# A change to a kernel

A Trainium2 kernel in raw Bass. Each change is traced through the code before it is run; then its result is given, and at the end why.

## The inputs

From the reference program:

~~~python
D_MODEL = 1024
BATCH = 1
SEQ = 1024
DEPTH = 1
A_HEADS = 4
A_QK_DIM = 64
A_WIDTH = A_HEADS * 2 * A_QK_DIM
Q_BLOCK = 128
N_BUCKETS = 32
MAX_DISTANCE = 128
B_HEADS = 4
B_HEAD_DIM = 64
B_WIDTH = B_HEADS * B_HEAD_DIM
B_DECAY_LORA = 64
B_AAA_LORA = 64
B_GATE_LORA = 128
B_LNX_EPS = 64e-5
C_GROUPS = 4
C_GROUP_DIM = 64
C_WIDTH = C_GROUPS * C_GROUP_DIM
CHUNK = 128
A_COLS = 3 * A_WIDTH
B_COLS = 3 * B_WIDTH + B_DECAY_LORA + B_AAA_LORA + B_GATE_LORA
C_COLS = 2 * C_WIDTH
IN_COLS = A_COLS + B_COLS + C_COLS
MIX_WIDTH = A_WIDTH + B_WIDTH + C_WIDTH
N_EXPERTS = 64
TOP_K = 8
N_GROUPS = 8
TOPK_GROUPS = 4
EXPERTS_PER_GROUP = N_EXPERTS // N_GROUPS
D_EXPERT = 256
D_SHARED = 256
ROUTED_SCALE = 2.5
EXPERT_BLOCK = 256
RMS_EPS = 1e-6
kernel_name = 'hybrid_diffattn_rwkv7_gmlp_moe_block'
~~~

The reference program's inputs, by name, type and shape:

~~~text
x: float32 [1, 1024, 1024]
c: float32 [1, 1024]
w_ada: float32 [1, 1024, 6144]
b_ada: float32 [1, 6144]
norm_pre_mix: float32 [1, 1024]
norm_post_mix: float32 [1, 1024]
norm_pre_ffn: float32 [1, 1024]
norm_post_ffn: float32 [1, 1024]
w_in: float32 [1, 1024, 3072]
w_out: float32 [1, 1024, 1024]
rel_bias_table: float32 [32, 4]
diff_lambda: float32 [1, 4, 64]
diff_subln: float32 [1, 128]
rwkv_mu: float32 [1, 1024]
rwkv_w0: float32 [1, 256]
rwkv_w2: float32 [1, 64, 256]
rwkv_a0: float32 [1, 256]
rwkv_a2: float32 [1, 64, 256]
rwkv_g2: float32 [1, 128, 256]
rwkv_k_k: float32 [1, 256]
rwkv_k_a: float32 [1, 256]
rwkv_r_k: float32 [1, 4, 64]
rwkv_lnx_g: float32 [1, 256]
rwkv_lnx_b: float32 [1, 256]
gmlp_ln_g: float32 [1, 256]
gmlp_ln_b: float32 [1, 256]
gmlp_w_s: float32 [1, 4, 128, 128]
gmlp_b_s: float32 [1, 4, 128]
router_w: float32 [1, 1024, 64]
router_bias: float32 [1, 64]
exp_w1: float32 [1, 64, 1024, 256]
exp_w3: float32 [1, 64, 1024, 256]
exp_w2: float32 [1, 64, 256, 1024]
shared_w1: float32 [1, 1024, 256]
shared_w3: float32 [1, 1024, 256]
shared_w2: float32 [1, 256, 1024]
~~~

## The kernel

This version passes the check below. Parts that the changes do not touch are left out, as marked.

~~~python
import concourse.bass as bass
from concourse import mybir
from contextlib import ExitStack
import math
import numpy as np
F32 = mybir.dt.float32
F32R = mybir.dt.float32r
ALU = mybir.AluOpType
ACT = mybir.ActivationFunctionType
AX = mybir.AxisListType
P = 128
D = 1024
S = 1024
NT = S // P
KC = D // P
BANK = 512
# ... lines 17 to 31 left out
class Steps:
    def __init__(self, eng, sem):
        self.eng, self.sem, self.n = eng, sem, 0
    def then(self, ins):
        self.n += 1
        ins.then_inc(self.sem, 1)
        self.eng.wait_ge(self.sem, self.n)
    def restart(self):
        self.eng.sem_inc(self.sem, 1)
        self.eng.sem_clear(self.sem)
        self.n = 0
def project(nc, io, dr, keep):
    COLS = [A_COLS + B_COLS, A_COLS, A_COLS + BANK, 2 * AW, 0, AW]
    Z, PB0, PB1, V, Q, K = range(6)
    UNITS = 8
    RING = 6
    HALF = 2 * D
    GELU_AT = lambda t: 5 + 4 * t
    ADA_AT = [u for u in range(5, 6 * UNITS) if u % 5 in (0, 2, 4)][:2 * KC]
    with ExitStack() as ctx:
        sb = lambda n, s, dt=F32: ctx.enter_context(nc.sbuf_tensor(n, s, dt))
        spent = keep["spent"]
        def sem(n):
            spent.append(ctx.enter_context(nc.semaphore(n)))
            return spent[-1]
        hT = [sb(f"hT_{n}", [P, KC, S], F32R) for n in ("high", "low")]
# ... lines 58 to 60 left out
        w_high = [sb(f"w_in_high{j}", [P, KC, BANK], F32R) for j in range(2)]
        w_low = [nc.alloc_sbuf_tensor_at(f"w_in_low{j}", [P, KC, BANK], F32R, offset=w_at + j * KC * BANK * 4) for j in range(2)]
        acc = [sb(f"ada_sum{j}", [P, HALF]) for j in range(2)]
# ... lines 64 to 72 left out
        bank = [ctx.enter_context(nc.psum_tensor(f"pbank{n}", [P, BANK], F32)) for n in range(8)]
# ... lines 74 to 81 left out
        ident, upper, eps = keep["ident"], keep["upper"], keep["eps"]
# ... lines 83 to 107 left out
        act_step, dve_step = sem("act_step"), sem("dve_step")
# ... lines 109 to 113 left out
        pieces = [slice(2 * i, 2 * i + 2) for i in range(4)]
# ... lines 115 to 200 left out
        def _(act):
# ... lines 202 to 205 left out
            def split(g, i):
                act.wait_ge(w_in[g % 2][i], g // 2 * 16 + 16)
                act.copy(w_high[g % 2][:, pieces[i], :], w_raw[g % 2][:, pieces[i], :]).then_inc(high_done, 1)
# ... lines 209 to 223 left out
            for b in range(2):
                for k in range(KC):
# ... lines 226 to 228 left out
                    at, col, add = h_bank(b, k), scale[:, k:k + 1], shift[:, k:k + 1]
# ... lines 230 to 265 left out
            for u in range(6 * UNITS):
# ... lines 267 to 272 left out
                t, at = divmod(u - GELU_AT(0), 4)
# ... lines 274 to 282 left out
        def _(dve):
            step = Steps(dve, dve_step)
            tt, ts, stt = dve.tensor_tensor, dve.tensor_scalar, dve.scalar_tensor_tensor
# ... lines 286 to 314 left out
            def low(g, i):
# ... lines 316 to 326 left out
            for j in range(2):
                half = slice(4 * j, 4 * j + 4)
# ... lines 329 to 390 left out
            for u in range(6 * UNITS):
# ... lines 392 to 396 left out
                t, at = divmod(u - GELU_AT(0), 4)
# ... lines 398 to 434 left out
        def _(pe):
# ... lines 436 to 439 left out
            def first_column_sums(part, ps):
                for n in range((part.stop - part.start) // P):
                    at = part.start + n * P
# ... lines 443 to 463 left out
            PASSES = ((0, 0), (0, 1), (1, 0))
# ... lines 465 to 485 left out
            for u in range(4, 6 * UNITS):
# ... lines 487 to 507 left out
                t, at = divmod(u + 1 - GELU_AT(0), 4)
# ... lines 509 to 535 left out
def attend(nc, io, dr, keep):
    with ExitStack() as ctx:
        sb = lambda n, s: ctx.enter_context(nc.sbuf_tensor(n, s, F32))
        cleared, keep["spent"] = keep["spent"], []
        spent = keep["spent"]
        def sem(n):
            spent.append(ctx.enter_context(nc.semaphore(n)))
            return spent[-1]
        ident, qT, kT, v, bias = keep["ident"], keep["qT"], keep["kT"], keep["v"], keep["bias"]
# ... lines 545 to 548 left out
        aT = [sb(f"attnT{b}", [P, (NT, NT // 2)[b], P]) for b in range(2)]
# ... lines 550 to 556 left out
        consts_in, lam_dot, lam_exp, dve_step, act_step = (sem(n) for n in (
# ... lines 558 to 624 left out
        def _(dve):
            step = Steps(dve, dve_step)
            tt, ts, stt = dve.tensor_tensor, dve.tensor_scalar, dve.scalar_tensor_tensor
# ... lines 628 to 711 left out
SUB = P // 2
# ... lines 713 to 737 left out
def rwkv(nc, io, dr, keep):
    HALF = math.exp(-0.5)
    with ExitStack() as ctx:
        sb = lambda n, s: ctx.enter_context(nc.sbuf_tensor(n, s, F32))
        cleared, keep["spent"] = keep["spent"], []
        spent = keep["spent"]
        def sem(n):
            spent.append(ctx.enter_context(nc.semaphore(n)))
            return spent[-1]
        bank = [ctx.enter_context(nc.psum_tensor(f"bank{n}", [P, BANK], F32)) for n in range(8)]
        ident = keep["ident"]
# ... lines 749 to 764 left out
        dve_step, act_step, pool_step, w_out_in, ready = (sem(n) for n in ("rwkv_dve_step", "rwkv_act_step", "rwkv_pool_step", "w_out_in", "rwkv_ready"))
# ... lines 766 to 772 left out
        ta_mm, taT_ready, U_mm, U_ready, state_mm, state_ready, Y_mm, y_copy, y_var, y_rstd, y_ready = (sem(n) for n in (
# ... lines 774 to 779 left out
        half = lambda h: slice(64 * (h % 2), 64 * (h % 2) + 64)
# ... lines 781 to 791 left out
        at_mm = lambda c, k, e: (c * 7 + k) * 2 + e + 1
# ... lines 793 to 989 left out
        def _(dve):
            step = Steps(dve, dve_step)
            tt, ts, stt = dve.tensor_tensor, dve.tensor_scalar, dve.scalar_tensor_tensor
# ... lines 993 to 1166 left out
        def _(pe):
# ... lines 1168 to 1286 left out
            def grams(c):
                w = chunk[c % 2]
                pe.wait_ge(opsT_ready, c + 1)
                for a in range(2):
                    for x in range(2):
                        at = (2 * a + x) * P
# ... lines 1293 to 1381 left out
E, F, TOP_K, NG, TOPK_GROUPS = 64, 256, 8, 8, 4
EG = E // NG
FC = F // P
ROUTED_SCALE = 2.5
BLOCKS = E + (S * TOP_K - E) // P
NB = BLOCKS + 6
SLOTS, PREFETCHED = 4, 2
# ... lines 1389 to 1394 stand in the diff
class RouteLane:
    def __init__(self, sb, bank, j):
        f = lambda n, *s: sb(f"{n}{j}", [P, *s])
        self.t0, self.t1, self.p0, self.p1 = bank[4 * j:4 * j + 4]
        self.ym, self.x, self.x2, self.h2, self.ysh = (f(n, D) for n in ("ymix_tile", "x_in", "x2_tile", "h2_tile", "y_shared"))
# ... lines 1400 to 1410 left out
        self.sg, self.acts, self.aT = f("sh_sig", F), f("sh_act", F), f("sh_actT", FC, P)
def norm_route_experts(nc, io, dr, keep, out):
    with ExitStack() as ctx:
        ends = {}
        def sb(n, s, dt=F32):
            made = ctx.enter_context(nc.sbuf_tensor(n, s, dt))
            ends[n] = nc.sbuf_base
# ... lines 1418 to 1424 stand in the diff
        ws13, ws2 = sb("shared_w13", [P, 2, KC, F]), sb("shared_w2", [P, FC, D])
        ws13_high = sb("shared_w13_high", [P, 2, KC, F], F32R)
        slot1_at = keep["parts_at"] + KC * D * 4
        post, scale, shift = (nc.alloc_sbuf_tensor_at(n, [P, D], F32, offset=slot1_at + j * D * 4) for j, n in enumerate(("post_scale", "scale2", "shift2")))
        e_bias = sb("router_bias", [P, E])
        ones, strict, before = sb("ones", [P, P]), sb("strict", [P, P]), sb("group_before", [P, NG, NG])
# ... lines 1431 to 1436 left out
        a.ym, b.ym, b.x, b.x2, b.h2, b.ysh = b.h2, b.ysh, b.ym, b.x, a.ym, b.x2
# ... lines 1438 to 1447 left out
        row_f, row, list_rows = sb("list_row_f", [P, 1]), sb("list_row", [P, 1], mybir.dt.int32), sb("list_rows", [P, P])
        ps_a, ps_b, ps_c = lane[0].t0, lane[0].t1, lane[1].t0
        lists_out, lists_in, W_out = [sem(f"lists_out{j}") for j in range(2)], sem("lists_prefilled"), [sem(f"weights_out{j}") for j in range(2)]
        consts_in, weights_in, zero_done, zero_out, dve_step, act_step = (sem(n) for n in (
            "r_consts_in", "r_weights_in", "r_zero_done", "r_zero_out", "r_dve_step", "r_act_step"))
        x_in, x2_out, h2_out = ([sem(f"{n}{j}") for j in range(2)] for n in ("r_x_in", "x2_out", "h2_out"))
        ym_in, acc_out, idx, idx_ready = keep["ym_in"], keep["acc_out"], keep["idx"], keep["idx_ready"]
        yT_high, yT_low, wo_high, wo_low, ws_high, ws_low, h2T_cast, h2T_low = (sem(n) for n in (
            "r_yT_high", "r_yT_low", "r_wo_high", "r_wo_low", "r_ws_high", "r_ws_low", "r_h2T_high", "r_h2T_low"))
        half_mm, yT_mm, proj_mm, up_mm, hT_mm, pos_mm, route_mm, aT_mm, down_mm = (sem(n) for n in (
# ... lines 1458 to 1462 left out
        sched_mm, sched_sums, sched_ends, row_ready, rows_in, rows_T, tab_done = (sem(n) for n in (
            "s_mm", "s_sums", "s_ends", "s_row_ready", "s_rows_in", "s_rows_T", "s_tab"))
# ... lines 1465 to 1471 stand in the diff
        kp = lambda x: x.rearrange("(k p) n -> p k n", p=P)
        rows = lambda t: slice(t * P, (t + 1) * P)
        nth = lambda t: 16 * (t // 2)
        y_parts = lambda t: yT_s[1] if t == 1 else yT_s[0]
        PASSES = ((0, 0), (0, 1), (1, 0))
        PIECES = [(which, slice(half * KC // 2, (half + 1) * KC // 2)) for which in range(2) for half in range(2)]
        block = ctx.enter_context(nc.Block())
        @block.sync
        def _(sp):
# ... lines 1481 to 1498 left out
            sp.dma_start(dr["h2"][S:S + P, 0:D], lane[0].ysh[:]).then_inc(zero_out, 16)
            sp.dma_start(dr["h2"][S:S + P, D:], lane[0].ysh[:, 0:E]).then_inc(zero_out, 16)
            sp.dma_start(dr["acc"][S:S + P, :], lane[0].ysh[:]).then_inc(zero_out, 16)
            sp.dma_start(dr["lists"], io["c_lists"]).then_inc(lists_in, 16)
            for r in range(-1, NT + 2):
# ... lines 1504 to 1514 left out
                if r + 1 < NT:
# ... lines 1516 to 1521 left out
                    sp.dma_start(dr["h2"][rows(t), 0:D], lane[t % 2].h2[:]).then_inc(h2_out[t % 2], 16)
# ... lines 1523 to 1525 left out
                if r >= 2:
                    t = r - 2
                    sp.wait_ge(ysh_done, 2 * t + 2)
                    sp.dma_start(dr["acc"][rows(t), :], lane[t % 2].ysh[:]).then_inc(acc_out[t % 2], 16)
# ... lines 1530 to 1536 left out
        def _(pool):
# ... lines 1538 to 1542 left out
            for t in range(NT):
                w = lane[t % 2]
                pool.wait_ge(pos_done, t + 1)
                for n in range(TOP_K):
                    pool.indirect_dma_start(flat, bass.IndirectOffsetOnAxis(ap=w.dest[:, n:n + 1], axis=0), ids[:, t:t + 1], None).then_inc(lists_out[t % 2], 16)
                pool.wait_ge(wt_done, t + 1)
                pool.dma_start(dr["h2"][rows(t), D:], w.wt[:]).then_inc(W_out[t % 2], 16)
# ... lines 1550 to 1552 left out
            pool.indirect_dma_start(list_rows[:], None, dr["lists"], bass.IndirectOffsetOnAxis(ap=row[:], axis=0)).then_inc(rows_in, 16)
            pool.wait_ge(proj_mm, NT)
            pool.wait_ge(hT_mm, NT)
            for j in range(2):
                pool.wait_ge(W_out[j], nth(NT))
                pool.wait_ge(h2_out[j], nth(NT))
# ... lines 1559 to 1565 stand in the diff
        def _(act):
            load_exp_and_ln(nc, act)
            step = Steps(act, act_step)
            eps = keep["eps"][:, 0:1]
            def y_cast(t):
                w, high = lane[t % 2], y_parts(t)[0]
                act.wait_ge(yT_mm, t + 1)
                act.copy(high[:, 0:4, :], k4(w.t0[:]))
                act.copy(high[:, 4:8, :], k4(w.t1[:])).then_inc(yT_high, 1)
# ... lines 1575 to 1578 left out
            def y_norm(t):
                w = lane[t % 2]
                act.wait_ge(proj_mm, t + 1)
                act.activation(w.sq[:, BANK:], w.p1[:], ACT.Square, accum_out=w.st[:, 1:2]).then_inc(sq_done, 1)
# ... lines 1583 to 1591 left out
            def h_copy(t):
                w = lane[t % 2]
                act.wait_ge(hT_mm, t + 1)
                if t >= 2:
                    act.wait_ge(up_mm, t - 1)
                act.copy(w.h2T[:, 0:4, :], k4(w.t0[:]))
                act.copy(w.h2T[:, 4:8, :], k4(w.t1[:])).then_inc(h2T_done, 1)
            def h_cast(t):
                act.wait_ge(h2T_done, t + 1)
                act.copy(h2T_s[t % 2][0][:], lane[t % 2].h2T[:]).then_inc(h2T_cast, 1)
# ... lines 1602 to 1670 left out
        def _(dve):
            step = Steps(dve, dve_step)
            tt, ts, stt = dve.tensor_tensor, dve.tensor_scalar, dve.scalar_tensor_tensor
# ... lines 1674 to 1742 left out
            def choose(t):
# ... lines 1744 to 1758 left out
                ts(w.sel[:], w.left[:], DROP, None, ALU.is_equal).then_inc(sel_done, 1)
            def weigh(t):
# ... lines 1761 to 1768 left out
                ts(w.wt[:], w.rw[:], w.ws[:, 2:3], ROUTED_SCALE, ALU.mult, ALU.mult).then_inc(wt_done, 1)
            def places(t):
# ... lines 1771 to 1778 left out
                ts(w.dest[:], w.top[:], -1.0, None, ALU.add).then_inc(pos_done, 1)
# ... lines 1780 to 1785 left out
            def block_ends():
                dve.wait_ge(sched_mm, 2)
                step.then(dve.tensor_copy(end[:], ps_b[0:E, 0:1]))
                ts(ind[:], iota_b[0:E, :], end[:], None, ALU.is_ge).then_inc(sched_ends, 1)
            def block_rows():
                dve.wait_ge(sched_mm, 3)
                step.then(stt(row_f[:], ps_b[:, 2 * E:2 * E + 1], float(LISTS), iota_c[:], ALU.mult, ALU.add))
# ... lines 1793 to 1811 stand in the diff
                    dve.wait_ge(stage["w_high"], n + 1)
                    tt(stage["w13_s"][0][1][:, which, k], stage["w13"][:, 0, which, k], stage["w13_s"][0][0][:, which, k],
                       ALU.subtract).then_inc(stage["w_low"], 1)
            y_rest(0)
            for k in range(KC):
                dve.wait_ge(wo_high, k + 1)
                tt(w_out_s[1][:, k, :], w_out[:, k, :], w_out_s[0][:, k, :], ALU.subtract).then_inc(wo_low, 1)
            y_rest(1)
            for r in range(-1, NT - 2):
# ... lines 1821 to 1840 left out
                if r == 0:
                    for n, (which, k) in enumerate(PIECES):
                        dve.wait_ge(ws_high, n + 1)
                        tt(ws13_s[1][:, which, k], ws13[:, which, k], ws13_s[0][:, which, k], ALU.subtract).then_inc(ws_low, 1)
# ... lines 1845 to 1891 left out
        def _(pe):
# ... lines 1893 to 1985 left out
            def down(t, halves=(0, 1)):
                w = lane[t % 2]
                pe.wait_ge(aT_done, t + 1)
                for n in halves:
                    for k in range(FC):
                        q = mm((w.p0, w.p1)[n][:], w.aT[:, k, :], ws2[:, k, n * BANK:(n + 1) * BANK], start=(k == 0), stop=(k == FC - 1))
                    q.then_inc(down_mm, 1)
# ... lines 1993 to 2023 left out
            mm(ps_a[0:E, 0:1], seen[:], ones[:, 0:1], start=True, stop=True).then_inc(sched_mm, 1)
            up(NT - 1, range(0, 4))
            pe.wait_ge(sched_sums, 1)
            mm(ps_b[0:E, 0:1], upper[0:E, 0:E], nblk[:], start=True, stop=True).then_inc(sched_mm, 1)
# ... lines 2028 to 2033 left out
            mm(ps_a[:, NB:2 * NB], slot_step[:], ind[:], start=True, stop=True).then_inc(sched_mm, 1)
            transpose_act(NT - 2)
            down(NT - 2)
            transpose_act(NT - 1)
            down(NT - 1)
            pe.wait_ge(rows_in, 16)
# ... lines 2040 to 2046 stand in the diff
    raw = keep["w_experts"]
    w13 = raw[:, :, 0:2 * KC * F].rearrange("p s (a k f) -> p s a k f", a=2, k=KC)
    w2 = raw[:, :, 2 * KC * F:].rearrange("p s (k d) -> p s k d", k=FC)
    def at(n, s, offset, dt=F32):
        return nc.alloc_sbuf_tensor_at(n, s, dt, offset=offset)
# ... lines 2052 to 2083 stand in the diff
                         "at_mm", "aT_ready", "dn_mm", "y_ready", "e_y_out", "e_y_free"))
    TURNS = (BLOCKS + 3) // 4
    post, x2 = keep["post2"], [keep["x2"][t // 4][:, t % 4, :] for t in range(NT)]
    acc_tile = [nc.alloc_sbuf_tensor_at(f"acc_tile{t}", [P, D], F32, offset=keep["acc_at"][t]) for t in range(NT)]
    acc_post = [nc.alloc_sbuf_tensor_at(f"acc_post{t}", [P, D], F32, offset=W_OUT_AT + t * D * 4) for t in range(NT)]
    squares = [nc.alloc_sbuf_tensor_at(f"acc_squares{n}", [P, D], F32, offset=half1 + n * D * 4) for n in range(2)]
# ... lines 2090 to 2103 stand in the diff
                before = (s - 1) % SLOTS
# ... lines 2105 to 2111 stand in the diff
            sp.sem_inc(w13_ready, 1)
        for s in range(SLOTS):
            load(s, s, 0, None)
        sp.wait_ge(tab_done, 1)
        with sp.Fori(1, E // SLOTS) as i:
            for s in range(SLOTS):
                load(i * SLOTS + s, s, i, i * SLOTS + s - SLOTS)
# ... lines 2119 to 2128 stand in the diff
            sp.dma_start(acc_tile[t][:], dr["acc"][t * P:(t + 1) * P, :]).then_inc(acc_in[t], 16)
        for t in range(NT):
            sp.wait_ge(sums, t + 1)
            sp.dma_start(out[0][t * P:(t + 1) * P, :], x2[t]).then_inc(outs, 16)
        sp.wait_ge(outs, 16 * NT)
    def gpsimd(pool):
        pool.wait_ge(tab_done, 1)
        nb = n_blocks(pool)
        pool.sem_inc(y_free, 3)
# ... lines 2138 to 2144 stand in the diff
        with pool.Fori(0, TURNS) as i:
            with pool.If(nb > i * 4):
                for j in range(4):
                    b = i * 4 + j
                    pool.wait_ge(x_mm, b + 1)
                    pool.wait_ge(xw_ready, b + 1)
                    gather(b + 4, j)
                    pool.wait_ge(y_ready, b + 2)
# ... lines 2153 to 2206 stand in the diff
        for t in range(NT):
            act.wait_ge(acc_in[t], 16)
            f_after.then(act.activation(squares[t % 2][:], acc_tile[t][:], ACT.Square, accum_out=f_st[:, t, 0:1]))
# ... lines 2210 to 2265 stand in the diff
            dve.wait_ge(acc_in[t], 16)
            dve.tensor_tensor(acc_post[t][:], acc_tile[t][:], post[:], ALU.mult).then_inc(posted, 1)
# ... lines 2268 to 2275 left out
    def tensor(pe):
        pe.wait_ge(tab_done, 1)
        nb = n_blocks(pe)
        pe.sem_inc(dn_mm, 1)
# ... lines 2280 to 2295 stand in the diff
        with pe.Fori(0, TURNS) as i:
            with pe.If(nb > i * 4):
                for j in range(4):
# ... lines 2299 to 2319 stand in the diff
    w13 = keep["w_experts"][:, s, 0:2 * KC * F].rearrange("p (a k f) -> p a k f", a=2, k=KC)
    for which, name in enumerate(("exp_w1", "exp_w3")):
        view = io[name][0].rearrange("e (p k) f -> e p k f", p=P)[bass.ds(e, 1)].squeeze(0)
        for half in range(2):
            k = slice(half * KC // 2, (half + 1) * KC // 2)
            eng.dma_start(w13[:, which, k], view[:, k, :]).then_inc(keep["w13_in"][s], 16)
def load_down(eng, io, keep, e, s):
    w2 = keep["w_experts"][:, s, 2 * KC * F:].rearrange("p (k d) -> p k d", k=FC)
    view = io["exp_w2"][0].rearrange("e (p k) d -> e p k d", p=P)[bass.ds(e, 1)].squeeze(0)
    for half in range(FC):
        eng.dma_start(w2[:, half], view[:, half, :]).then_inc(keep["w2_in"][s], 16)
# ... lines 2331 to 2335 left out
def constants():
# ... lines 2337 to 2341 left out
    lower, upper = s > t, s < t
    half = s // SUB == t // SUB
# ... lines 2344 to 2365 left out
        "c_halves": f(-math.exp(-0.5) * np.concatenate([s < SUB, s >= SUB], 1)),
    }
# ... lines 2368 to 2374 stand in the diff
            keep["bias"] = nc.alloc_sbuf_tensor_at("bias", [P, AH, 2 * P], F32, offset=BIAS_AT)
            project(nc, io, dr, keep)
            keep["rwkv_in"] = ctx.enter_context(nc.semaphore("rwkv_in"))
            at, keep["rwkv"] = RWKV_AT, {}
            for n, s in (("wa0", [P, 2 * BW]), ("k_k", [P, BW]), ("k_a", [P, BW]), ("r_k", [P, BW]), ("lnx_g", [P, BW]),
                         ("lnx_b", [P, BW]), ("wa2", [P, 2 * BW]), ("g2", [P, BW]), ("mask4", [P, 4, SUB]), ("masks", [P, 4, SUB]), ("cum_m", [P, P]),
                         ("halves_m", [P, 2])):
                keep["rwkv"][n] = nc.alloc_sbuf_tensor_at(n, s, F32, offset=at)
                at += 4 * math.prod(s[1:])
            keep["mixed"] = [nc.alloc_sbuf_tensor_at(f"p_mixed{j}", [P, B_COLS], F32, offset=MIXED_AT + j * B_COLS * 4) for j in range(NT)]
# ... lines 2385 to 2395 stand in the diff
            keep[n] = [ctx.enter_context(nc.semaphore(f"{n}{s}")) for s in range(SLOTS)]
        keep["w_out"] = nc.alloc_sbuf_tensor_at("w_out", [P, KC, D], F32, offset=W_OUT_AT)
# ... lines 2398 to 2410 stand in the diff
        'w_in', 'w_out', 'rel_bias_table', 'diff_lambda', 'diff_subln', 'rwkv_mu', 'rwkv_w0', 'rwkv_w2', 'rwkv_a0', 'rwkv_a2',
        'rwkv_g2', 'rwkv_k_k', 'rwkv_k_a', 'rwkv_r_k', 'rwkv_lnx_g', 'rwkv_lnx_b', 'gmlp_ln_g', 'gmlp_ln_b', 'gmlp_w_s', 'gmlp_b_s',
        'router_w', 'router_bias', 'exp_w1', 'exp_w3', 'exp_w2', 'shared_w1', 'shared_w3', 'shared_w2']
# ... lines 2414 to 2420 stand in the diff
        io[name] = nc.dram_tensor(f"in_{name}", a.shape, mybir.dt.from_np(a.dtype), kind="ExternalInput").ap()
    out = nc.dram_tensor("out_x", (1, S, D), F32, kind="ExternalOutput").ap()
    dr = {
        "rows": nc.dram_tensor("rows", (1, 6 * D), F32).ap(),
        "mixed": nc.dram_tensor("mixed", (S, B_COLS), F32).ap(),
        "bias_by_dist": nc.dram_tensor("bias_by_dist", (AH, P, 3 * P), F32).ap(),
        "x2": nc.dram_tensor("x2", (S, D), F32).ap(),
        "h2": nc.dram_tensor("h2", (S + P, D + E), F32).ap(),
        "lists": nc.dram_tensor("lists", (E * LISTS + 1, P), F32).ap(),
        "acc": nc.dram_tensor("acc", (S + P, D), F32).ap(),
        "ymix": nc.dram_tensor("ymix", (S, D), F32).ap(),
# ... lines 2432 to 2435 left out
~~~

## The check

Each version is built for the chip and then run in the instruction-level simulator with its race detector on. The run must end, and the outputs must be finite and agree with the reference within bounds. A version can fail by a data race, a semaphore race, a deadlock, NaN or inf, wrong values, a read of memory that it has not written, or a refusal by the build. The simulator fills memory that was never written with NaN and refuses most reads of bytes that still belong to an earlier tile.

## Change 1, to the kernel above

~~~diff
--- before.py
+++ after.py
@@ -1389,6 +1389,7 @@
 MIXED_AT = 111 * 1024
 YMIX_AT = 165536
 W_OUT_AT, RWKV_AT, BIAS_AT = 191 * 1024, 171 * 1024, 202 * 1024
+SLOTS_AT = 20640
 XG_AT = [118944, 118944 + 4352, 165536, 165536 + 4352]
 LISTS = S // P
 DROP = -3.0e38
@@ -1418,7 +1419,8 @@
             return made
         sem = lambda n: ctx.enter_context(nc.semaphore(n))
         cleared = keep["spent"]
-        bank = [ctx.enter_context(nc.psum_tensor(f"rbank{n}", [P, BANK], F32)) for n in range(8)]
+        banks = ctx.enter_context(nc.psum_tensor("rbank", [P, 8, BANK], F32))
+        bank = [banks[:, n, :] for n in range(8)]
         ident, upper, w_out, seen, tab, lists = (keep[n] for n in ("ident", "upper", "w_out", "seen", "tab", "list_ids"))
         h2T_high = [sb("h2T_high0", [P, KC, P], F32R)]
         w_r = sb("router_w", [P, KC, E])
@@ -1465,7 +1467,7 @@
         wt_done, first_in = sem("r_weights"), sem("s_first_in")
         first = sb("first_list", [P, 1])
         w13_in, xg_in = keep["w13_in"], keep["xg_in"]
-        keep["x2_out"], keep["tab_done"], keep["rbank"] = x2_out, tab_done, bank
+        keep["x2_out"], keep["tab_done"], keep["rbank"] = x2_out, tab_done, banks
         stage = experts(nc, io, dr, keep, out, ctx)
         k4 = lambda x: x.rearrange("p (k n) -> p k n", k=4)
         row_of = lambda n: dr["rows"][:, n * D:(n + 1) * D].partition_broadcast(P)
@@ -1559,7 +1561,7 @@
                 pool.wait_ge(x2_out[j], nth(NT))
             for n in range(4):
                 pool.wait_ge(idx_ready, n + 1)
-                pool.indirect_dma_start(keep["xg"][n][:], None, dr["h2"], bass.IndirectOffsetOnAxis(ap=idx[n][:], axis=0),
+                pool.indirect_dma_start(keep["xg"][n][:], None, dr["h2"], bass.IndirectOffsetOnAxis(ap=idx[n][:, 1:2], axis=0),
                                          bounds_check=S - 1, oob_is_err=False).then_inc(xg_in[n], 16)
             stage["gpsimd"](pool)
         @block.scalar
@@ -1793,19 +1795,19 @@
                 step.then(tt(row_f[:], row_f[:], ps_b[:, 2 * E + 1:2 * E + 2], ALU.subtract))
                 ts(row[:], row_f[:], float(E * LISTS), None, ALU.min).then_inc(row_ready, 1)
                 e_raw, slot = (ps_a[:, n * NB:(n + 1) * NB] for n in range(2))
-                ts(tab[0:1, 0, :], e_raw[0:1, :], E - 1.0, None, ALU.min)
-                dve.tensor_copy(tab[0:1, 1, :], slot[0:1, :])
-                dve.tensor_copy(tab[0:1, 2, 0:E], ps_b[0:1, E:2 * E])
-                ts(tab[0:1, 3, 0:E], ps_b[0:1, E:2 * E], 4.0, None, ALU.mult).then_inc(tab_done, 1)
+                ts(tab[0:1, 0:NB], e_raw[0:1, :], E - 1.0, None, ALU.min)
+                dve.tensor_copy(tab[0:1, NB:2 * NB], slot[0:1, :])
+                dve.tensor_copy(tab[0:1, 2 * NB:2 * NB + E], ps_b[0:1, E:2 * E])
+                ts(tab[0:1, 2 * NB + E:2 * NB + 2 * E], ps_b[0:1, E:2 * E], 4.0, None, ALU.mult).then_inc(tab_done, 1)
                 step.then(dve.tensor_copy(lists[:, P:NB], empty[:].to_broadcast([P, NB - P])))
             def first_rows():
                 dve.wait_ge(rows_T, 1)
                 step.then(dve.tensor_copy(lists[:, 0:P], ps_c[:, 0:P]))
                 for j in range(1, 4):
-                    dve.tensor_copy(idx[j][:], lists[:, j:j + 1]).then_inc(idx_ready, 1)
+                    dve.tensor_copy(idx[j][:, 1:2], lists[:, j:j + 1]).then_inc(idx_ready, 1)
             def first_row():
                 dve.wait_ge(first_in, 16)
-                dve.tensor_copy(idx[0][:], first[:]).then_inc(idx_ready, 1)
+                dve.tensor_copy(idx[0][:, 1:2], first[:]).then_inc(idx_ready, 1)
             def split_first(pieces):
                 for n in pieces:
                     which, k = PIECES[n]
@@ -2040,7 +2042,6 @@
             pe.transpose(ps_c[:, 0:P], list_rows[:], ident[:]).then_inc(rows_T, 1)
             stage["tensor"](pe)
 def experts(nc, io, dr, keep, out, ctx):
-    I32 = mybir.dt.int32
     DE = D + E
     sem = lambda n: ctx.enter_context(nc.semaphore(n))
     ident, tab, lists, tab_done, x2_out = keep["ident"], keep["tab"], keep["list_ids"], keep["tab_done"], keep["x2_out"]
@@ -2052,32 +2053,30 @@
     idx, xg, acc_out = keep["idx"], keep["xg"], keep["acc_out"]
     row = DE * 4
     xg01, xg23 = XG_AT[0], XG_AT[2]
-    w2_low = at("w2_low", [P, 2, BANK], xg01 + 2 * row, F32R)
-    w2_high = [at(f"w2_high{n}", [P, BANK], xg01 + 2 * row + (2 + n) * BANK * 4, F32R) for n in range(2)]
+    w2_s = [keep["w2_high"], at("w2_low", [P, FC, D], xg01 + 2 * row, F32R)]
     sg = at("act", [P, F], xg01 + 2 * row + 4 * BANK * 4)
     y1_at = xg01 + 2 * row + 4 * BANK * 4 + F * 4
     half1 = y1_at + 2 * D * 4
     small = xg23 + 2 * row + 5 * D * 4
+    w13_at = W_OUT_AT - P * 4
     xT = [at("xT_high", [P, KC, P], y1_at + D * 4, F32R), at("xT_low", [P, KC, P], small - D * 4, F32R)]
-    w13_s = [[at(f"w13_{n}0", [P, 2, KC, F], W_OUT_AT + j * 4 * D * 4, F32R) for j, n in enumerate(("high", "low"))],
+    w13_s = [[at(f"w13_{n}0", [P, 2, KC, F], w13_at + j * 4 * D * 4, F32R) for j, n in enumerate(("high", "low"))],
              [at("w13_high1", [P, 2, KC, F], half1, F32R), at("w13_low1", [P, 2, KC, F], xg23 + 2 * row, F32R)]]
     y = [at("y_rows0", [P, D], half1 + 4 * D * 4), at("y_rows1", [P, D], y1_at)]
     assert half1 + 5 * D * 4 <= xg23
-    aT_s = [at("actT_high", [P, P], W_OUT_AT + 8 * D * 4, F32R), at("actT_low", [P, P], small, F32R)]
-    wslot = [at(f"slot_w{j}", [P, 1], small + P * 4 + j * 32) for j in range(4)]
-    sidx = [at(f"scatter_idx{j}", [P, 1], small + P * 4 + (4 + j) * 32, I32) for j in range(4)]
-    assert small + P * 4 + 8 * 32 <= W_OUT_AT and W_OUT_AT + 8 * D * 4 + P * 4 <= 224 * 1024
-    aT = keep["upper"]
-    w2_s = [[w2_high[n][:], w2_low[:, n]] for n in range(2)]
-    PASSES = ((0, 0), (0, 1), (1, 0))
-    PIECES = [(which, slice(half * KC // 2, (half + 1) * KC // 2)) for which in range(2) for half in range(2)]
-    bank = keep["rbank"]
-    ps_x, ps_y, ps_h, ps_a = bank[0:2], bank[2:4], bank[4], bank[5:5 + FC]
+    aT_s = [at("actT_high", [P, FC, P], w13_at + 8 * D * 4, F32R), keep["actT_low"]]
+    wslot = [at(f"slot_w{j}", [P, 1], small + j * 32) for j in range(4)]
+    assert small + 4 * 32 <= w13_at and w13_at + 8 * D * 4 + FC * P * 4 < 224 * 1024
+    banks = keep["rbank"]
+    k8 = lambda x: x.rearrange("p b (k n) -> p (b k) n", k=KC // 2)
+    ps_x, ps_y, ps_h = banks[:, 0:2, :], banks[:, 2:4, :], banks[:, 4, :]
+    ps_a = banks[:, 5, 0:FC * P].rearrange("p (k n) -> p k n", k=FC)
+    list_turns = lists[:, 0:NB // 4 * 4].rearrange("p (n c) -> p c n", c=4)
     held = sem("held")
     w13_in, w2_in = keep["w13_in"], keep["w2_in"]
-    w13_ready, w2_ready, dve_step = sem("w13_ready"), sem("w2_ready"), sem("e_dve_step")
+    w13_ready, w2_ready = sem("w13_ready"), sem("w2_ready")
     w_high, w_low, x_low = sem("w_high"), sem("w_low"), sem("x_low")
-    aT_high, d_high, d_low = sem("aT_high"), sem("w2_high"), sem("w2_low")
+    aT_high, d_high, d_low = sem("aT_high"), sem("d_high"), sem("d_low")
     xg_in, idx_ready = keep["xg_in"], keep["idx_ready"]
     x_mm, x_copied, xw_ready, up_mm, silu_done, act_ready, at_mm, aT_ready, dn_mm, y_ready, y_out, y_free = (
         sem(n) for n in ("x_mm", "x_copied", "xw_ready", "up_mm", "silu_done", "act_ready",
@@ -2090,14 +2089,17 @@
     f_st = nc.alloc_sbuf_tensor_at("f_stats", [P, NT, 3], F32, offset=keep["acc_at"][NT])
     f_step, acc_in = sem("f_act_step"), [sem(f"acc_in{t}") for t in range(NT)]
     f_rstd, posted, sums, outs = sem("f_rstd"), sem("f_posted"), sem("f_sums"), sem("f_out")
+    ENDS, ENDS4 = 2 * NB, 2 * NB + E
     def n_blocks(eng):
-        return eng.value_load(tab[0:1, 2, E - 1:E], min_val=E, max_val=BLOCKS)
-    def entry(eng, which, n, hi):
-        return eng.value_load(tab[0:1, which, bass.ds(n, 1)], min_val=0, max_val=hi)
+        return eng.value_load(tab[0:1, ENDS + E - 1:ENDS + E], min_val=E, max_val=BLOCKS)
+    def expert_of(eng, n):
+        return eng.value_load(tab[0:1, bass.ds(n, 1)], min_val=0, max_val=E - 1)
+    def slot_of(eng, n):
+        return eng.value_load(tab[0:1, bass.ds(n + NB, 1)], min_val=0, max_val=SLOTS - 1)
     def sync(sp):
         def load(e, s, turn, after):
             if after is not None:
-                sp.wait_ge(w_low, sp.value_load(tab[0:1, 3, bass.ds(after, 1)], min_val=4, max_val=4 * BLOCKS))
+                sp.wait_ge(w_low, sp.value_load(tab[0:1, bass.ds(after + ENDS4, 1)], min_val=4, max_val=4 * BLOCKS))
             if after is not None or s >= PREFETCHED:
                 load_up(sp, io, keep, e, s)
             if after is not None or s:
@@ -2105,7 +2107,7 @@
                 sp.wait_ge(w2_in[before], turn * 32 + (32 if s else 0))
                 sp.sem_inc(w2_ready, 1)
             if after is not None:
-                sp.wait_ge(dn_mm, sp.value_load(tab[0:1, 2, bass.ds(after, 1)], min_val=1, max_val=BLOCKS) + 1)
+                sp.wait_ge(d_low, sp.value_load(tab[0:1, bass.ds(after + ENDS, 1)], min_val=1, max_val=BLOCKS))
             if after is not None or s >= PREFETCHED:
                 load_down(sp, io, keep, e, s)
             sp.wait_ge(w13_in[s], turn * 64 + 64)
@@ -2119,10 +2121,10 @@
         sp.wait_ge(w2_in[SLOTS - 1], E // SLOTS * 32)
         sp.sem_inc(w2_ready, 1)
         for half in range(2):
-            sp.wait_ge(w_low, sp.value_load(tab[0:1, 3, E - SLOTS + 1 + half:E - SLOTS + 2 + half], min_val=4, max_val=4 * BLOCKS))
+            sp.wait_ge(w_low, sp.value_load(tab[0:1, ENDS4 + E - SLOTS + 1 + half:ENDS4 + E - SLOTS + 2 + half], min_val=4, max_val=4 * BLOCKS))
             for t in range(4 * half, 4 * half + 4):
                 sp.dma_start(keep["x2"][half][:, t % 4, :], dr["x2"][t * P:(t + 1) * P, :]).then_inc(keep["x2_in"][half], 16)
-        sp.wait_ge(dn_mm, sp.value_load(tab[0:1, 2, E - SLOTS + 1:E - SLOTS + 2], min_val=1, max_val=BLOCKS) + 1)
+        sp.wait_ge(d_low, sp.value_load(tab[0:1, ENDS + E - SLOTS + 1:ENDS + E - SLOTS + 2], min_val=1, max_val=BLOCKS))
         sp.dma_start(keep["post2"][:], dr["rows"][:, 5 * D:6 * D].partition_broadcast(P)).then_inc(keep["post_in"], 16)
         sp.wait_ge(y_out, n_blocks(sp) * 16)
         for t in range(NT):
@@ -2138,7 +2140,7 @@
         def gather(n, j):
             pool.wait_ge(idx_ready, n + 1)
             pool.sem_inc(held, 1)
-            pool.indirect_dma_start(xg[j][:], None, dr["h2"], bass.IndirectOffsetOnAxis(ap=idx[j][:], axis=0),
+            pool.indirect_dma_start(xg[j][:], None, dr["h2"], bass.IndirectOffsetOnAxis(ap=idx[j][:, 1:2], axis=0),
                                      bounds_check=S - 1, oob_is_err=False).then_inc(xg_in[j], 16)
         for j in range(2):
             pool.wait_ge(acc_out[j], 8 * NT)
@@ -2153,54 +2155,55 @@
                     pool.sem_inc(held, 1)
                     pool.wait_ge(y_out, b * 16)
                     pool.sem_inc(y_free, 1)
-                    pool.indirect_dma_start(dr["acc"], bass.IndirectOffsetOnAxis(ap=sidx[j][:], axis=0), y[j % 2][:], None,
+                    pool.indirect_dma_start(dr["acc"], bass.IndirectOffsetOnAxis(ap=idx[j][:, 0:1], axis=0), y[j % 2][:], None,
                                             bounds_check=S - 1, oob_is_err=False, compute_op=ALU.add).then_inc(y_out, 16)
         pool.wait_ge(y_out, (nb + 3) // 4 * 64)
     def scalar(act):
         act.wait_ge(tab_done, 1)
         nb = n_blocks(act)
-        act.sem_inc(y_ready, 1)
-        def x_copy(n):
+        def x_copy(n, j):
             act.wait_ge(x_mm, n + 1)
-            act.copy(xT[0][:, 0:4, :], ps_x[0][:].rearrange("p (k n) -> p k n", k=4))
-            act.copy(xT[0][:, 4:8, :], ps_x[1][:].rearrange("p (k n) -> p k n", k=4)).then_inc(x_copied, 1)
-        def split(n, par, pieces):
-            e, w = entry(act, 0, n, E - 1), entry(act, 1, n, SLOTS - 1)
+            act.copy(xT[0][:], k8(ps_x)).then_inc(x_copied, 1)
+            act.copy(wslot[j][:], xg[j][:, bass.ds(expert_of(act, n) + D, 1)]).then_inc(xw_ready, 1)
+        def split(n, par, which):
+            e, w = expert_of(act, n), slot_of(act, n)
             act.wait_ge(w13_ready, e + 1)
-            for which, k in pieces:
-                act.copy(w13_s[par][0][:, which, k], w13[:, bass.ds(w, 1), which, k].squeeze(1)).then_inc(w_high, 1)
+            for a in which:
+                act.copy(w13_s[par][0][:, a], w13[:, bass.ds(w, 1), a].squeeze(1)).then_inc(w_high, 2)
         def down_operands(n):
             act.wait_ge(at_mm, n + 1)
-            act.copy(aT_s[0][:], ps_a[1][:, 0:P]).then_inc(aT_high, 1)
-            e, w = entry(act, 0, n, E - 1), entry(act, 1, n, SLOTS - 1)
+            act.copy(aT_s[0][:], ps_a).then_inc(aT_high, 1)
+            e, w = expert_of(act, n), slot_of(act, n)
             act.wait_ge(w2_ready, e + 1)
-            for half in range(2):
-                act.copy(w2_s[half][0], w2[:, bass.ds(w, 1), 1, half * BANK:(half + 1) * BANK].squeeze(1)).then_inc(d_high, 1)
+            act.wait_ge(dn_mm, n + 1)
+            act.copy(w2_s[0][:], w2[:, bass.ds(w, 1)].squeeze(1)).then_inc(d_high, 1)
         def silu(n):
             act.wait_ge(up_mm, n + 1)
             act.activation(sg[:], ps_h[:, 0:F], ACT.Silu).then_inc(silu_done, 1)
-        x_copy(0)
+        def y_copy(n, j):
+            act.wait_ge(y_free, n + 3)
+            act.wait_ge(dn_mm, n + 2)
+            act.copy(y[j % 2][:].rearrange("p (b n) -> p b n", b=2), ps_y).then_inc(y_ready, 1)
+        x_copy(0, 0)
         act.wait_ge(x2_out[1], 8 * NT)
-        split(1, 1, PIECES)
+        split(1, 1, range(2))
         act.wait_ge(acc_out[0], 8 * NT)
         silu(0)
-        x_copy(1)
-        split(2, 0, PIECES[:2])
+        x_copy(1, 1)
+        split(2, 0, range(1))
         act.wait_ge(acc_out[1], 8 * NT)
         with act.Fori(0, TURNS) as i:
             with act.If(nb > i * 4):
                 for j in range(4):
                     b = i * 4 + j
                     down_operands(b)
-                    split(b + 2, j % 2, PIECES[2:])
+                    y_copy(b - 1, (j + 3) % 4)
+                    split(b + 2, j % 2, range(1, 2))
                     act.wait_ge(act_ready, b + 1)
                     silu(b + 1)
-                    x_copy(b + 2)
-                    split(b + 3, (j + 1) % 2, PIECES[:2])
-                    act.wait_ge(y_free, b + 3)
-                    act.wait_ge(dn_mm, b + 2)
-                    act.copy(y[j % 2][:, 0:BANK], ps_y[0][:])
-                    act.copy(y[j % 2][:, BANK:], ps_y[1][:]).then_inc(y_ready, 1)
+                    x_copy(b + 2, (j + 2) % 4)
+                    split(b + 3, (j + 1) % 2, range(1))
+        y_copy((nb + 3) // 4 * 4 - 1, 3)
         load_exp_and_ln(nc, act)
         f_after = Steps(act, f_step)
         act.wait_ge(w_low, (nb + 3) // 4 * 16 + 8)
@@ -2210,56 +2213,46 @@
             f_after.then(act.activation(f_st[:, t, 1:2], f_st[:, t, 0:1], ACT.Ln, scale=1.0 / D, bias=keep["eps"][:, 0:1]))
             act.activation(f_st[:, t, 2:3], f_st[:, t, 1:2], ACT.Exp, scale=-0.5).then_inc(f_rstd, 1)
     def vector(dve):
-        step = Steps(dve, dve_step)
         dve.wait_ge(tab_done, 1)
         nb = n_blocks(dve)
-        def index(n, j):
-            dve.tensor_copy(idx[j][:], lists[:, bass.ds(n, 1)]).then_inc(idx_ready, 1)
-        def split_rest(n, par, pieces):
-            w = entry(dve, 1, n, SLOTS - 1)
-            for m in pieces:
-                which, k = PIECES[m]
-                dve.wait_ge(w_high, n * 4 + m + 1)
-                dve.tensor_tensor(w13_s[par][1][:, which, k], w13[:, bass.ds(w, 1), which, k].squeeze(1),
-                                  w13_s[par][0][:, which, k], ALU.subtract).then_inc(w_low, 1)
+        def indices(i, j):
+            dve.wait_ge(y_free, i * 4 + j + 1)
+            dve.tensor_copy(idx[j][:], list_turns[:, j, bass.ds(i, 2)]).then_inc(idx_ready, 1)
+        def split_rest(n, par, which):
+            w = slot_of(dve, n)
+            for a in which:
+                dve.wait_ge(w_high, n * 4 + 2 * a + 2)
+                dve.tensor_tensor(w13_s[par][1][:, a], w13[:, bass.ds(w, 1), a].squeeze(1), w13_s[par][0][:, a],
+                                  ALU.subtract).then_inc(w_low, 2)
+        def act_rest(n):
+            dve.wait_ge(aT_high, n + 1)
+            dve.tensor_tensor(aT_s[1][:], ps_a, aT_s[0][:], ALU.subtract).then_inc(aT_ready, 1)
         def down_rest(n):
-            w = entry(dve, 1, n, SLOTS - 1)
-            dve.wait_ge(aT_high, n + 1)
-            dve.tensor_tensor(aT_s[1][:], ps_a[1][:, 0:P], aT_s[0][:], ALU.subtract).then_inc(aT_ready, 1)
-            for half in range(2):
-                dve.wait_ge(d_high, n * 2 + half + 1)
-                dve.tensor_tensor(w2_s[half][1], w2[:, bass.ds(w, 1), 1, half * BANK:(half + 1) * BANK].squeeze(1), w2_s[half][0],
-                                  ALU.subtract).then_inc(d_low, 1)
-        def x_rest(n, j):
+            w = slot_of(dve, n)
+            dve.wait_ge(d_high, n + 1)
+            dve.tensor_tensor(w2_s[1][:], w2[:, bass.ds(w, 1)].squeeze(1), w2_s[0][:], ALU.subtract).then_inc(d_low, 1)
+        def x_rest(n):
             dve.wait_ge(x_copied, n + 1)
-            dve.tensor_tensor(xT[1][:, 0:4, :], ps_x[0][:].rearrange("p (k n) -> p k n", k=4), xT[0][:, 0:4, :], ALU.subtract)
-            dve.tensor_tensor(xT[1][:, 4:8, :], ps_x[1][:].rearrange("p (k n) -> p k n", k=4), xT[0][:, 4:8, :], ALU.subtract).then_inc(x_low, 1)
-            dve.tensor_copy(wslot[j][:], xg[j][:, bass.ds(entry(dve, 0, n, E - 1) + D, 1)]).then_inc(xw_ready, 1)
+            dve.tensor_tensor(xT[1][:], k8(ps_x), xT[0][:], ALU.subtract).then_inc(x_low, 1)
         def activate(n, j):
             dve.wait_ge(silu_done, n + 1)
             dve.wait_ge(xw_ready, n + 1)
             dve.scalar_tensor_tensor(sg[:], sg[:], wslot[j][:], ps_h[:, F:2 * F], ALU.mult, ALU.mult).then_inc(act_ready, 1)
-        x_rest(0, 0)
-        split_rest(1, 1, (0, 1, 2, 3))
+        x_rest(0)
+        split_rest(1, 1, range(2))
         activate(0, 0)
-        x_rest(1, 1)
+        x_rest(1)
         with dve.Fori(0, TURNS) as i:
             with dve.If(nb > i * 4):
                 for j in range(4):
                     b = i * 4 + j
-                    dve.wait_ge(at_mm, b + 1)
-                    dve.wait_ge(dn_mm, b + 1)
-                    dve.tensor_copy(aT[:], ps_a[0][:, 0:P])
-                    dve.wait_ge(y_free, b + 1)
-                    dve.wait_ge(idx_ready, b + 1)
-                    step.then(dve.tensor_copy(sidx[j][:], idx[j][:]))
-                    index(b + 4, j)
-                    split_rest(b + 2, j % 2, (0, 1))
+                    split_rest(b + 2, j % 2, range(1))
+                    act_rest(b)
+                    indices(i, j)
                     down_rest(b)
-                    split_rest(b + 2, j % 2, (2, 3))
+                    split_rest(b + 2, j % 2, range(1, 2))
                     activate(b + 1, (j + 1) % 4)
-                    x_rest(b + 2, (j + 2) % 4)
-                step.restart()
+                    x_rest(b + 2)
         dve.wait_ge(y_ready, (nb + 3) // 4 * 4 + 1)
         dve.wait_ge(keep["post_in"], 16)
         def times_post(t):
@@ -2280,16 +2273,35 @@
         def x_transpose(n, j, turn):
             pe.wait_ge(xg_in[j], turn * 16 + 16)
             for k in range(KC):
-                q = pe.transpose(ps_x[k // 4][:, (k % 4) * P:(k % 4 + 1) * P], xg[j][:, 0:D].rearrange("p (c k) -> p k c", k=KC)[:, k, :], ident[:])
+                q = pe.transpose(ps_x[:, k // 4, (k % 4) * P:(k % 4 + 1) * P], xg[j][:, 0:D].rearrange("p (c k) -> p k c", k=KC)[:, k, :], ident[:])
             q.then_inc(x_mm, 1)
         def up(n, par):
+            pe.wait_ge(x_copied, n + 1)
+            pe.wait_ge(w_high, n * 4 + 4)
+            up_pass(n, par, 0, 0)
             pe.wait_ge(w_low, n * 4 + 4)
+            up_pass(n, par, 0, 1)
             pe.wait_ge(x_low, n + 1)
+            up_pass(n, par, 1, 0).then_inc(up_mm, 1)
+        def up_pass(n, par, a, z):
             for k in range(KC):
-                for m, (a, z) in enumerate(PASSES):
-                    q = pe.matmul(ps_h[:].rearrange("p (a n) -> p a n", a=2), xT[a][:, k, :], w13_s[par][z][:, :, k, :],
-                                  start=(k == 0 and m == 0), stop=(k == KC - 1 and m == 2))
-            q.then_inc(up_mm, 1)
+                q = pe.matmul(ps_h.rearrange("p (a n) -> p a n", a=2), xT[a][:, k, :], w13_s[par][z][:, :, k, :],
+                              start=(k + a + z == 0), stop=(k == KC - 1 and a == 1))
+            return q
+        def down(n):
+            pe.wait_ge(y_ready, n + 1)
+            pe.wait_ge(d_high, n + 1)
+            down_pass(0, 0)
+            pe.wait_ge(aT_ready, n + 1)
+            down_pass(1, 0)
+            pe.wait_ge(d_low, n + 1)
+            down_pass(0, 1).then_inc(dn_mm, 1)
+        def down_pass(a, z):
+            for half in range(2):
+                for k in range(FC):
+                    q = pe.matmul(ps_y[:, half, :], aT_s[a][:, k, :], w2_s[z][:, k, half * BANK:(half + 1) * BANK],
+                                  start=(k + a + z == 0), stop=(k == FC - 1 and z == 1))
+            return q
         x_transpose(0, 0, 0)
         up(0, 0)
         x_transpose(1, 1, 0)
@@ -2299,21 +2311,11 @@
                     b = i * 4 + j
                     pe.wait_ge(act_ready, b + 1)
                     for k in range(FC):
-                        q = pe.transpose(ps_a[k][:, 0:P], sg[:].rearrange("p (c k) -> p k c", k=FC)[:, k, :], ident[:])
+                        q = pe.transpose(ps_a[:, k, :], sg[:].rearrange("p (c k) -> p k c", k=FC)[:, k, :], ident[:])
                     q.then_inc(at_mm, 1)
                     up(b + 1, (j + 1) % 2)
                     x_transpose(b + 2, (j + 2) % 4, i + (j + 2) // 4)
-                    e, w = entry(pe, 0, b, E - 1), entry(pe, 1, b, SLOTS - 1)
-                    pe.wait_ge(w2_ready, e + 1)
-                    pe.wait_ge(aT_ready, b + 1)
-                    pe.wait_ge(y_ready, b + 1)
-                    for n in range(2):
-                        pe.matmul(ps_y[n][:], aT[:], w2[:, bass.ds(w, 1), 0, n * BANK:(n + 1) * BANK].squeeze(1), start=True, stop=False)
-                    for n in range(2):
-                        pe.wait_ge(d_low, b * 2 + n + 1)
-                        for m, (a, z) in enumerate(PASSES):
-                            q = pe.matmul(ps_y[n][:], aT_s[a][:], w2_s[n][z], start=False, stop=(m == 2))
-                    q.then_inc(dn_mm, 1)
+                    down(b)
     return {"sync": sync, "gpsimd": gpsimd, "scalar": scalar, "vector": vector, "tensor": tensor,
             "w13_s": w13_s, "w13": w13, "w_high": w_high, "w_low": w_low}
 def load_up(eng, io, keep, e, s):
@@ -2368,7 +2370,11 @@
 def build(nc, io, out, dr):
     with ExitStack() as ctx:
         sb = lambda n, s: ctx.enter_context(nc.sbuf_tensor(n, s, F32))
-        keep = {"spent": [], "ident": sb("ident", [P, P]), "upper": sb("upper", [P, P]), "eps": sb("eps", [P, 4])}
+        w2_high = ctx.enter_context(nc.sbuf_tensor("w2_high", [P, FC, D], F32R))
+        keep = {"spent": [], "w2_high": w2_high, "ident": sb("ident", [P, P])}
+        keep["upper_at"] = nc.sbuf_base
+        keep["upper"] = sb("upper", [P, P])
+        keep["eps"] = sb("eps", [P, 4])
         with ExitStack() as qkv:
             for n, s in (("qT", [P, AH, S]), ("kT", [P, AH, S]), ("v", [P, NT, AW])):
                 keep[n] = qkv.enter_context(nc.sbuf_tensor(n, s, F32))
@@ -2385,11 +2391,14 @@
             attend(nc, io, dr, keep)
         for n, s in (("seen", [P, E]), ("list_ids", [P, NB])):
             keep[n] = sb(n, s)
-        keep["tab"] = ctx.enter_context(nc.sbuf_tensor("tab", [1, 4, NB], mybir.dt.int32))
+        second_half = (nc.sbuf_base - keep["upper_at"]) // 4
+        sb("actT_low_end", [P, P])
+        keep["actT_low"] = nc.alloc_sbuf_tensor_at("actT_low", [P, FC, second_half], F32R, offset=keep["upper_at"])[:, :, 0:P]
+        keep["tab"] = ctx.enter_context(nc.sbuf_tensor("tab", [1, 2 * NB + 2 * E], mybir.dt.int32))
         keep["ym_in"] = [ctx.enter_context(nc.semaphore(f"ymix_in{j}")) for j in range(2)]
         keep["ymix_first"] = [nc.alloc_sbuf_tensor_at(f"ymix_first{j}", [P, D], F32, offset=YMIX_AT + j * D * 4) for j in range(2)]
         keep["idx_ready"] = ctx.enter_context(nc.semaphore("idx_ready"))
-        keep["idx"] = [ctx.enter_context(nc.sbuf_tensor(f"idx{j}", [P, 1], mybir.dt.int32)) for j in range(4)]
+        keep["idx"] = [ctx.enter_context(nc.sbuf_tensor(f"idx{j}", [P, 2], mybir.dt.int32)) for j in range(4)]
         keep["xg_in"], keep["acc_out"] = ([ctx.enter_context(nc.semaphore(f"{n}{j}")) for j in range(m)] for n, m in (("xg_in", 4), ("acc_out", 2)))
         keep["xg"] = [nc.alloc_sbuf_tensor_at(f"gathered{j}", [P, D + E], F32, offset=XG_AT[j]) for j in range(4)]
         for n in ("w13_in", "w2_in"):
@@ -2398,13 +2407,15 @@
         rwkv(nc, io, dr, keep)
         keep["post_in"], keep["x2_in"] = ctx.enter_context(nc.semaphore("post_in")), [ctx.enter_context(nc.semaphore(f"x2_kept_in{n}")) for n in range(2)]
         slots_at = (nc.sbuf_base + 31) // 32 * 32
+        assert slots_at <= SLOTS_AT
+        free_at, slots_at = slots_at, SLOTS_AT
         keep["w_experts"] = nc.alloc_sbuf_tensor_at("w_experts", [P, SLOTS, 3 * KC * F], F32, offset=slots_at)
         keep["parts_at"] = slots_at
         assert slots_at + SLOTS * 3 * KC * F * 4 <= XG_AT[0]
         keep["post2"] = nc.alloc_sbuf_tensor_at("post2", [P, D], F32, offset=slots_at + (3 * KC + 2 * KC) * F * 4)
         keep["x2"] = [nc.alloc_sbuf_tensor_at(f"x2_kept{half}", [P, 4, D], F32, offset=slots_at + (1 + half) * 3 * KC * F * 4) for half in range(2)]
         keep["acc_at"] = [slots_at + n * D * 4 for n in (0, 1, 2, 3, 4, 5, 11, 16, 17)]
-        with nc.sbuf_tensor("w_prefetched", [P, PREFETCHED, 3 * KC * F], F32):
+        with nc.sbuf_tensor("w_prefetched", [P, (SLOTS_AT - free_at) // 4 + PREFETCHED * 3 * KC * F], F32):
             norm_route_experts(nc, io, dr, keep, out)
 DUMP = ["rows", "mixed", "ymix", "x2", "h2", "acc", "out_x"]
 _INS = ['x', 'c', 'w_ada', 'b_ada', 'norm_pre_mix', 'norm_post_mix', 'norm_pre_ffn', 'norm_post_ffn',
@@ -2414,7 +2425,7 @@
 def kernel(**inputs):
     import concourse.bacc as bacc
     from concourse.bass_utils import run_bass_kernel_spmd
-    nc = bacc.Bacc("TRN2", target_bir_lowering=False, num_devices=1)
+    nc = bacc.Bacc("TRN2", target_bir_lowering=False, num_devices=1, dynamic_dma_scratch_size=8192)
     arrays, io = {}, {}
     for name, a in [(n, np.ascontiguousarray(inputs[n])) for n in _INS] + list(constants().items()):
         arrays[f"in_{name}"] = a
~~~

### Trace

1. The diff, hunk by hunk.
- Constants: `SLOTS_AT = 20640`.
- Route PSUM: eight bank tensors become one `[P, 8, BANK]` tensor with `bank[n]` views, and `rbank` is the whole.
- First gathers and `first_rows`/`first_row`: `idx[n]` is `[P, 2]` and the gather uses column 1.
- `tab`: flat, offsets 0, NB, 2NB, 2NB+E.
- Expert buffers: `w2_high` at the bottom of SBUF, `w2_low` `[P, FC, D]`, `w13_at`, `aT_s` `[P, FC, P]`, `wslot` moved, `sidx` gone.
- Sync: the w2 reload and `post2` wait on `d_low`, not `dn_mm`.
- Pool: scatter through `idx[j][:, 0:1]`.
- Scalar: takes the `wslot` copy, increments `w_high` by 2, and makes a delayed `y_copy(b - 1)`; `sem_inc(y_ready)` is gone.
- Vector: `indices`, `act_rest`, whole `down_rest`; waits on `at_mm`, `dn_mm` and `idx_ready` are gone.
- Tensor: `up` and `down` become passes with staged waits; the `w2_ready` wait is gone.
- Build: `actT_low` over `upper` plus a tail, scratch 8192, padded `w_prefetched`.

2. Addresses. xg01 + 2·4352 = 127648. `w2_low` ends at 135840, `sg` at 136864 = `y1_at`, and `half1` = 145056; `half1` + 20480 = 165536 = xg23. `small` = 194720, +128 = 194848 ≤ `w13_at` = 195072. 195072 + 32768 + 1024 = 228864 < 229376. The slots end at 20640 + 98304 = 118944 = XG_AT[0]. The new 8192 bytes of `w2_high` equal the halved scratch if the default is 16 KiB per partition, the carveout the Trainium skill gives for SBUF. Whether a route tensor lies at 194720 to 195584 is in lines left out.

3. `actT_low`: k=0 sits on `upper`, and k=1 begins at the base recorded just before `actT_low_end`. Do `eps`, `seen` or `lists` get overwritten? The slice `[:, :, 0:P]` skips them.

4. `tab` has 394 entries. NB = 133 (BLOCKS 127). Largest expert index: b+3 = 130. Largest slot index: 130+133 = 263 < 266. `ENDS4` + 63 = 393. In range. `list_turns` has 33 columns per lane and i=31 reads 31 and 32.

5. `idx[j]`. At b, `indices` writes lists b and b+4, then `idx_ready` reaches b+5, which `gather(b + 4, j)` awaits before the scatter of b. Can it overwrite an index in use? `y_free >= b+1` means pool trip b-3 passed `y_out >= (b-3)*16`, so scatter b-4 has landed. Gather b landed because `x_rest(b)` already followed `x_copied`, `x_mm` and `xg_in`.

6. `y_ready`. For b=0, `y_copy(-1, 3)` needs `y_free` 2 (value 3) and `dn_mm` 1 (from `sem_inc`). It reads banks 2 and 3, fully written by the shared `down`, into y[1], and raises `y_ready` to 1, replacing the removed increment. `down(0)` waits for 1. For b=5, `y_copy(4)` needs `y_free` 7: pool trip 3, after scatter 2 landed, the previous user of y[0]. The last `y_copy(4T-1)` makes 4T+1, as vector waits. No scatter takes the dummy.

7. `w_high`: block 0 leaves 4, `split(1)` gives 8, `split(2)` first half 10, second 12; vector waits 6, 8, 10, 12. `w_low` keeps four per block. An engine-attached increment of 2 is new. The Trainium skill's overview lists compute increments as 1, but no shown tool message refuses 2, so some risk of a refusal stays.

8. w2 reload. PE no longer reads raw w2. `d_low >= ends` follows the vector read, which follows `d_high`. Expert e's first block is at least ends[e-4]+3, so the `split` that needs `w13_ready` comes after the needed `down_rest`; no cycle appears.

9. Loop reuse. `aT_s[0]` is written before the `dn_mm` wait, but `at_mm` n+1 follows `down(n-1)` on PE, whose matmuls complete in program order. `w2_high` is written after `dn_mm` n+1. `ps_a` is rewritten after `act_ready` b+1, later than `act_rest(b-1)`. `x_transpose(b+2)` follows `up(b+1)`, which waited for `x_low`. `wslot` is rewritten after `act_ready` b+1. Start flags in both passes open each bank once. All hold in steady state.

10. The first trip of `up`. The old code waited for `w_low` 4 and `x_low` 1 before any matmul. The new code waits for `x_copied` 1 and `w_high` 4, then `up_pass(0, 0, 0, 0)` writes `ps_h`, bank 4. Who used bank 4 last? `ps_c = lane[1].t0` is `bank[4]`. PE transposes `list_rows` into it and raises `rows_T`; vector's `first_rows` reads `ps_c[:, 0:P]` after that.

11. Does anything order that read before `up(0)`? The pool waits for `idx_ready` n+1 before using `idx[n]`, so the first increment must be `first_row`'s, for `idx[0]`. `first_rows` supplies increments 2 to 4 and so comes later on vector. Gather 0 needs only increment 1. The chain is then gather 0, `xg_in[0]`, `x_transpose(0)`, `x_mm`, scalar's `x_copy(0)`, `x_copied`, `up_pass`. None of these printed links waits for vector's bank 4 read. PE enters the stage straight after the `ps_c` transpose and waits only for `tab_done`, which precedes `first_rows`.

12. The old `x_low` wait closed this, since `x_rest(0)` runs on vector after the route code. That wait now stands after two passes have written bank 4. `w_high` comes from scalar; its route tail is left out, so a link there from a vector increment later than `first_rows` cannot be excluded, but none is printed.

13. Consequence: a vector read and a PE write of one bank and the same bytes without an edge. The Trainium skill's PSUM page calls for a semaphore guard by bank and quadrant. In later trips `act_ready` b+1 guards `ps_h`; only the entry is open. Banks 0 and 1 at entry are used as before.

14. Weighing. Steady-state counts, addresses and shapes hold. The increment of 2 and the unseen route tensors near 195072 are lesser risks. The weakest place is entry to `up(0)`, where moving `x_low` behind two passes leaves `first_rows` unordered against bank 4. The forecast is a data race there, with a hidden link on the scalar side as the main way to a pass.

Verdict before the run: it fails with a data race (chance of passing: 40 in 100).

### Result

The version failed with a data race.

~~~text
PsumBankConflict: PSUM bank conflict (core 0): PE WRITE(rbank) and the earlier DVE READ(rbank) both use PSUM bank 4, partitions 0-31, and nothing orders them: the earlier instruction is DVE instruction #1259 and engine PE is only synchronized with DVE instructions through #1258.
Prior Instruction I-10734 : DVE TensorCopy wait:S[s_rows_T]>=1 out=[dt.float32@list_ids_set:[[133, 128], [1, 128]]] in=[dt.float32@rbank_set+2048:[[4096, 128], [1, 128]]]  update:S[r_dve_step]++1
Current Instruction I-12188 :  PE Matmult wait:S[w_high]>=4 out=[dt.float32@rbank_set+2048:[[4096, 128], [1, 512]]] in=[dt.float32r@w13_high0_7989_set:[[4096, 128], [2048, 2], [1, 256]], dt.float32r@xT_high_7987_set:[[1024, 128], [1, 128]]] start_tensor_calc=True stop_tensor_calc=False tile_size=(128, 128) tile_position=(0, 0) 
~~~

## Trying a fix

Steps 10 to 13 found it: `I-10734`, DVE #1259, is the `ps_c` copy of `first_rows`; `I-12188` is the first matmul of `up(0, 0)`, after `w_high` 4. PE needs an edge past #1258; `idx_ready` 4 gives one and keeps the staged passes.

~~~diff
--- before.py
+++ after.py
@@ -2304,4 +2304,5 @@
             return q
         x_transpose(0, 0, 0)
+        pe.wait_ge(idx_ready, 4)
         up(0, 0)
         x_transpose(1, 1, 0)
~~~

Count 4 of `idx_ready` needs `first_row` and all three copies of `first_rows`, which follow the waited `ps_c` copy, so bank 4 is ordered. Later increments come from the same vector queue, after the counted ones, so the new wait should not race. `rows_T` was raised earlier on PE, so no cycle is seen. The simulator stopped before the loop; a fault hidden there, or in an unseen route buffer under `wslot`, is the main risk. Chance of passing: 82 in 100.

The patched version passed the check.

The pass confirms that `pe.wait_ge(idx_ready, 4)` orders the bank 4 read before `up(0, 0)` and that the loop behind it holds in the simulator; the patched version was not run on a chip. It is a cure: the fourth increment comes after the read. Given up is only the freedom of block 0's first two passes to start before vector's last index copy. The staged passes stay, and no other place shows as needing the wait.

## Why change 1 failed

The rule is the PSUM page's: guard PSUM between engines by semaphore, per bank and quadrant. Before the change, `pe.wait_ge(x_low, n + 1)` stood before every matmul of `up`, and `x_rest(0, 0)` runs on vector after the route code, so that wait covered the read.

By the same page, two engines in one bank and quadrant at once raise `PSUM_COLLISION`, and colliding reads return wrong data. A late read would also take matmul sums as list entries. The result on a chip can be wrong when the timing lets them meet (not run).

The trace in hindsight. The forecast was right. Steps 10 to 12 decided it: they traced bank 4 from `ps_c` to `ps_h`, followed gather 0's chain past `first_rows`, and saw `x_low` moved behind two passes.

Step 12 left open a hidden scalar link through `w_high`, resting on left-out lines. The message closes it: PE had waited for `w_high` at 4 and was still ordered only through #1258. Step 11 inferred from the pool's waits that `first_row` comes before `first_rows`; the message fits that. Step 7's doubt about increments of 2 and step 14's about unseen route tensors near 195072 are settled for this check by the patched version, which keeps both the increments and the addresses.

To carry over. When a wait is removed or moved behind the first matmuls of a loop prologue, check the first trip separately: find the last read or write of that PSUM bank by each other engine in the preceding phase and name the remaining wait that covers it.
